# A change to a kernel

A Trainium2 kernel in Tile. Each change is traced through the code before it is run; then its result is given, and at the end why.

## The inputs

From the reference program:

~~~python
D_MODEL = 2048
BATCH = 1
SEQ = 256
DEPTH = 2
GRID_W = 64
CTX_LEN = 256
HEAD_DIM = 128
N_Q_HEADS = 8
N_KV_HEADS = 2
Q_PER_KV = N_Q_HEADS // N_KV_HEADS
ATTN_W = N_Q_HEADS * HEAD_DIM
KV_W = N_KV_HEADS * HEAD_DIM
Q_BLOCK = 128
ATTN_SCALE = HEAD_DIM ** -0.5
ROPE_THETA = 10000.0
AXIS_DIM = HEAD_DIM // 2
N_FREQ = AXIS_DIM // 2
CONV_CH = 1024
CONV_WIDTH = 31
CHUNK = 128
SGU_W = D_MODEL
SGU_GROUPS = 8
SGU_GW = SGU_W // SGU_GROUPS
EV_SPLITS = [KV_W, 2 * KV_W, 2 * KV_W + ATTN_W, 2 * KV_W + 2 * ATTN_W,
             2 * KV_W + 2 * ATTN_W + 2 * CONV_CH]
EV_IN = 2 * KV_W + 2 * ATTN_W + 3 * CONV_CH
EV_MIX = ATTN_W + CONV_CH
OD_IN = 3 * SGU_W
N_EVEN = (DEPTH + 1) // 2
N_ODD = DEPTH // 2
EPS = 1e-6
kernel_name = "hybrid_gqa_conformer_sgu_prefix_block"
_first_inputs = setup_inputs
_narrow_inputs = setup_inputs
~~~

The reference program's inputs, by name, type and shape:

~~~text
x: float32 [1, 256, 2048]
c: float32 [1, 2048]
ctx: float32 [1, 256, 2048]
c_ctx: float32 [2048]
ada_w: float32 [2, 2048, 6144]
ada_b: float32 [2, 6144]
norm_g: float32 [2, 2048]
ev_w_in: float32 [1, 2048, 5632]
ev_q_norm: float32 [1, 128]
ev_k_norm: float32 [1, 128]
ev_dw_w: float32 [1, 31, 1024]
ev_dw_b: float32 [1, 1024]
ev_ln_g: float32 [1, 1024]
ev_ln_b: float32 [1, 1024]
ev_w_out: float32 [1, 2048, 2048]
od_w_in: float32 [1, 2048, 6144]
od_ln_g: float32 [1, 2048]
od_ln_b: float32 [1, 2048]
od_ws: float32 [1, 8, 128, 128]
od_bs: float32 [1, 8, 128]
od_w_out: float32 [1, 2048, 2048]
final_g: float32 [2048]
~~~

## The kernel

This version passes the check below.

~~~python
import math
from contextlib import ExitStack, nullcontext
import numpy as np
import concourse.bass as bass
import concourse.tile as tile
from concourse import mybir
from concourse.masks import make_identity
from concourse._compat import with_exitstack
F32 = mybir.dt.float32
F32R = mybir.dt.float32r
AF = mybir.ActivationFunctionType
ALU = mybir.AluOpType
AX = mybir.AxisListType
D = 2048
NKB = 16
T = 256
EPS = 1e-6
HD = 128
NQ = 8
NKV = 2
CW = 31
PAD = 15
SMALL = {}
_off = 0
for _n, _w in (
    ("ada_b", 96), ("norm_g", 32), ("dw_w", 8 * CW), ("dw_b", 8), ("ln_g", 8), ("ln_b", 8),
    ("od_ln_g", 16), ("od_ln_b", 16), ("final_g", 16),
):
    SMALL[_n] = (_off, _w)
    _off += _w
SMALL_W = _off
BANKS = {"acc": "a", "S": "s", "conv": "m", "ada": "m", "cbp": "c"}
BUFS = {'a': 3, 's': 1, 'm': 3, 'c': 1}
ZG = ()
S0 = 3
TL = (1, 0, 2, 2)
L0 = 2
CR = 2
L1 = 2
P2 = 4
NF = 3
HTB = 3
MH = 0
MP = 8
RT = 2
NB = 13
PB = 5
AD = 3
WP = 1
PSC = 1
KVB = 4
ORD = 0
NL = 80
RW = 9
RS = 4
LA = 12
SA = 4
P0 = 30
P1 = 134
PACE = 1.4
PACEA = 1.25
GROUPS = ((0, 2), (2, 2), (4, 4), (8, 4), (12, 4))
G = len(GROUPS)
KVG = ((), (0,), (1,), (2,), (3,))
KVL = 0
BG = (1,)
G1 = 0
EX = (3, 1, 18, 4, 14, 18)
XTRA = (0, 0, 0, 6, 0)
TSET = ((0, 4096), (0, 5120), (1, 0), (1, 2048), (1, 1024), (1, 3072), (1, 4096), (1, 5120))
NBLK = [(0, kind * D + k0 * 128, n * 128) for k0, n in GROUPS for kind in range(2)]
NOFF, _n = {}, 0
for _l, _c, _w in NBLK:
    NOFF[_l, _c] = _n
    _n += D * _w // (128 * 1024)
@with_exitstack
def backbone_kernel(
    ctx: ExitStack,
    tc: tile.TileContext,
    xT_d: bass.AP,
    cT_d: bass.AP,
    rows_d: bass.AP,
    cs_d: bass.AP,
    ccol_d: bass.AP,
    small_d: bass.AP,
    ada_d: bass.AP,
    adat_d: bass.AP,
    crow_d: bass.AP,
    w_kv: bass.AP,
    w_q: bass.AP,
    w_gate: bass.AP,
    w_out0: bass.AP,
    w_v: bass.AP,
    w_uz: bass.AP,
    w_out1: bass.AP,
    wsT_d: bass.AP,
    out_d: bass.AP,
):
    nc = tc.nc
    con = ctx.enter_context(tc.tile_pool(name="con", bufs=1))
    ring = ctx.enter_context(tc.tile_pool(name="ring", bufs=3))
    big = ctx.enter_context(tc.tile_pool(name="big", bufs=NB))
    tmp = ctx.enter_context(tc.tile_pool(name="tmp", bufs=2))
    psum = ctx.enter_context(tc.tile_pool(name="psum", bufs=8, space=bass.MemoryType.PSUM))
    cnt = [0]
    def ld(dst, src):
        i = nc.sync.dma_start(dst, src)
        cnt[0] += 1
        return tc.keep_in_program_order(i) if cnt[0] <= NL else i
    def bank(name):
        tag = BANKS.get(name, "m")
        return psum.tile([128, 512], F32, tag=tag, name=name, bufs=BUFS[tag])
    def s8(name, shape=(8, T), dt=F32):
        return big.tile([128] + list(shape), dt, tag="s8", name=name)
    xh = [s8(f"xT{i}") for i in range(2)]
    ld(xh[0], xT_d[:, 0:8, :])
    ccol = tmp.tile([128, NKB, 32], F32, tag="P", name="ccol", bufs=PB)
    nc.gpsimd.memset(ccol, 0.0)
    cin = con.tile([128, NKB, 2], F32, name="cin")
    ld(cin, ccol_d)
    nc.scalar.activation(ccol[:, :, 0:2], cin, AF.Silu)
    crow = tmp.tile([4, 512], F32, tag="sg", name="crow", bufs=3)
    ld(crow, crow_d)
    nc.scalar.activation(crow, crow, AF.Silu)
    rows = con.tile([10, 128], F32, name="rows")
    ld(rows, rows_d)
    ld(xh[1], xT_d[:, 8:16, :])
    small = con.tile([128, SMALL_W], F32, name="small")
    ld(small, small_d)
    def sm(n, i=0, w=None):
        o, tot = SMALL[n]
        return small[:, o + i : o + i + (tot if w is None else w)]
    ident = con.tile([128, 128], F32, name="ident")
    make_identity(nc, ident)
    onesD = con.tile([128, 32], F32, name="onesD")
    nc.vector.memset(onesD, 1.0 / D)
    onesC = con.tile([128, 32], F32, name="onesC")
    nc.vector.memset(onesC, 1.0 / 1024)
    ones1 = con.tile([128, 128], F32, name="ones1")
    nc.vector.memset(ones1, 1.0)
    epsc = con.tile([128, 1], F32, name="epsc")
    nc.vector.memset(epsc, EPS)
    rowh = con.tile([10, 128], F32R, name="rowh")
    rowl = con.tile([10, 128], F32R, name="rowl")
    nc.vector.tensor_copy(rowh, rows)
    nc.vector.tensor_tensor(out=rowl, in0=rows, in1=rowh.bitcast(F32), op=ALU.subtract)
    sel = con.tile([10, 10], F32R, name="sel")
    nc.vector.tensor_copy(sel, ident[0:10, 0:10])
    def bcast(dst, n, hi=rowh, lo=rowl, k=10):
        nc.tensor.matmul(dst, sel[0:k, n : n + 1].broadcast_to([k, 128]), hi, start=True, stop=False)
        nc.tensor.matmul(dst, sel[0:k, n : n + 1].broadcast_to([k, 128]), lo, start=False, stop=True)
    cb = s8("cb", (2048,))
    crh = tmp.tile([4, 512], F32R, tag="sg", name="crh", bufs=3)
    crl = tmp.tile([4, 512], F32R, tag="sg", name="crl", bufs=3)
    nc.vector.tensor_copy(crh, crow)
    nc.vector.tensor_tensor(out=crl, in0=crow, in1=crh.bitcast(F32), op=ALU.subtract)
    for q in range(4):
        pb = bank("cb_p")
        bcast(pb, q, crh, crl, 4)
        nc.scalar.copy(cb[:, q * 512 : (q + 1) * 512], pb)
    q4 = con.tile([128, 128], F32, name="q4")
    nc.vector.memset(q4, 0.0)
    for g in range(4):
        nc.vector.memset(q4[32 * g : 32 * g + 1, :], 1.0)
    def colsum(p, ones, src, n, tot):
        g = n % 4
        nc.tensor.matmul(p[32 * g : 32 * g + 32, :T], ones, src, start=n < 4, stop=n >= tot - 4, tile_position=(0, 32 * g))
    def colsum_all(p):
        r = tmp.tile([128, T], F32, tag="adar", name="csum", bufs=1)
        nc.scalar.copy(r, p[:, :T])
        o = bank("csum_p")
        nc.tensor.matmul(o[:, :T], q4, r, start=True, stop=True)
        return o
    def colsum_rstd(p):
        r = tmp.tile([128, T], F32, tag="adar", name="csum", bufs=1)
        nc.scalar.copy(r, p[:, :T])
        o = bank("csum_p")
        for c in range(2):
            nc.tensor.matmul(o[:, c : c + 1], r[:, c * 128 : c * 128 + 128], q4[:, 0:1], start=True, stop=True)
        rs = tmp.tile([128, 2], F32, tag="rs", name="rs", bufs=2)
        rsqrt(rs, o[:, 0:2])
        o = bank("csum_b")
        for c in range(2):
            nc.tensor.matmul(o[:, c * 128 : c * 128 + 128], rs[:, c : c + 1].broadcast_to([128, 128]), ident,
                             start=True, stop=True)
        return o[:, :T]
    wrm = con.tile([128, 1], F32, name="wrm")
    def warm(func):
        tc.keep_in_program_order(nc.scalar.activation(wrm, epsc, func))
    def rsqrt(dst, src):
        nc.scalar.activation(dst, src, AF.Sqrt, bias=epsc)
        nc.vector.reciprocal(dst, dst)
    def xb(kb):
        return xh[kb // 8][:, kb % 8, :]
    crit = {}
    def after(key):
        return tc.issue_after(crit[key]) if key in crit else nullcontext()
    modv = [con.tile([128, 3, NKB], F32, name=f"modv{i}") for i in range(2)]
    modc = con.tile([128, 2, NKB], F32, name="modc")
    class Job:
        raw = None
        pool = False
    def adat_pair(l, ca, cb_):
        ja, jb = adat_jobs(l, ca), adat_jobs(l, cb_)
        return [j for u in range(4) for js in (ja, jb) for j in js[4 * u : 4 * u + 4]]
    cbq = {"q": None}
    def cb_part(q):
        if cbq["q"] != q:
            cbq["q"], cbq["t"] = q, bank("cbp")
            nc.vector.tensor_copy(cbq["t"], cb[:, q * 512 : (q + 1) * 512])
    def adat_jobs(l, c0):
        js = []
        n = TSET.index((l, c0))
        res = tmp.tile([128, 8, 4], F32, tag="adat", name="adat", bufs=2)
        order = range(4) if n // 2 % 2 == 0 else range(3, -1, -1)
        for u, q in enumerate(order):
            for t in range(4):
                jb = Job()
                jb.kind = "A"
                def load(jb=jb, t=t, q=q):
                    jb.raw = ring.tile([128, 2, 512], F32, tag="raw", name="traw", bufs=RW)
                    ld(jb.raw, adat_d[n, q, t].rearrange("p (a b) -> p a b", a=2))
                def mm(jb=jb, t=t, q=q, u=u):
                    cb_part(q)
                    with after("crit"):
                        for k in range(2):
                            nc.vector.scalar_tensor_tensor(
                                out=jb.raw[:, k, :], in0=jb.raw[:, k, :], scalar=1.0, in1=cbq["t"], op0=ALU.mult,
                                op1=ALU.mult, accum_out=res[:, 2 * t + k, q : q + 1])
                    if t == 3 and u == 3:
                        kind, k0 = c0 // D, (c0 % D) // 128
                        dst = modv[l][:, kind, k0 : k0 + 8]
                        nc.vector.tensor_reduce(out=dst, in_=res, axis=AX.X, op=ALU.add)
                        nc.vector.tensor_tensor(out=dst, in0=dst, in1=sm("ada_b", l * 48 + c0 // 128, 8), op=ALU.add)
                        if kind == 1:
                            nc.vector.scalar_tensor_tensor(out=dst, in0=dst, scalar=1.0,
                                                           in1=sm("norm_g", l * NKB + k0, 8), op0=ALU.add, op1=ALU.mult)
                jb.load, jb.split, jb.mm = load, lambda: None, mm
                js.append(jb)
        return js
    def adan_jobs(l, c0, cw, slot=1):
        js = []
        nk = slot * 1024 // cw
        w = max(128, cw // 4)
        nq = cw // w
        st8 = {}
        for u in range(NKB // nk):
            jb = Job()
            jb.kind = "A"
            def load(jb=jb, u=u):
                if slot == 2:
                    jb.raw = s8("braw", (nk, cw))
                else:
                    jb.raw = ring.tile([128, nk, cw], F32, tag="raw", name="araw", bufs=RW)
                n0 = NOFF[l, c0] + u * slot
                ld(jb.raw.rearrange("p a c -> p (a c)").rearrange("p (s x) -> p s x", s=slot),
                   ada_d[n0 : n0 + slot].rearrange("s p x -> p s x"))
            def mm(jb=jb, u=u):
                if u == 0:
                    st8["p"] = bank("ada")
                for a in range(nk):
                    kb = u * nk + a
                    for q in range(nq):
                        g = q + nq * (kb % (4 // nq))
                        nc.tensor.matmul(st8["p"][32 * g : 32 * g + 32, :w], ccol[:, kb, :],
                                         jb.raw[:, a, q * w : (q + 1) * w], start=kb < 4 // nq, stop=kb >= NKB - 4 // nq,
                                         tile_position=(0, 32 * g))
                if u == NKB // nk - 1:
                    ada_fin(l, c0, cw, st8["p"])
            jb.load, jb.split, jb.mm = load, lambda: None, mm
            js.append(jb)
        return js
    def ada_fin(l, c0, cw, p):
        w = max(128, cw // 4)
        nq, nb = cw // w, w // 128
        r = tmp.tile([128, 256], F32, tag="adar", name="adar", bufs=1)
        nc.scalar.copy(r[:, :w], p[:, :w])
        pt = bank("adat")
        for b in range(nb):
            nc.tensor.transpose(pt[:, b * 128 : (b + 1) * 128], r[:, b * 128 : (b + 1) * 128], ident)
        kind, k0 = c0 // D, (c0 % D) // 128
        for i in range(2 if l == 0 and kind < 2 else 1):
            dst = (modc if i else modv[l])[:, kind, k0 : k0 + nq * nb].rearrange("p (g b) -> p g b", b=nb)
            src = pt[:, : nb * 128].rearrange("p (b g x) -> p g b x", g=4, x=32)[:, :, :, i]
            prev = sm("ada_b", l * 48 + c0 // 128, nq * nb).rearrange("p (g b) -> p g b", b=nb)
            for k in range(4 // nq):
                nc.vector.tensor_tensor(out=dst, in0=src[:, k * nq : (k + 1) * nq], in1=prev, op=ALU.add)
                prev = dst
            if kind == 1:
                ng = sm("norm_g", l * NKB + k0, nq * nb).rearrange("p (g b) -> p g b", b=nb)
                nc.vector.scalar_tensor_tensor(out=dst, in0=dst, scalar=1.0, in1=ng, op0=ALU.add, op1=ALU.mult)
    def w_job(src, width, mmf, tot=1024):
        jb = Job()
        jb.kind = "W"
        def load():
            jb.raw = ring.tile([128, tot], F32, tag="raw", name="raw", bufs=RW)
            ld(jb.raw, src)
        def split():
            jb.hi = ring.tile([128, tot // width, width], F32R, tag="whi", name="whi", bufs=RS)
            jb.lo = ring.tile([128, tot // width, width], F32R, tag="wlo", name="wlo", bufs=RS)
            hv = jb.hi.rearrange("p a b -> p (a b)")
            with after("critA"):
                nc.scalar.activation(hv, jb.raw, AF.Copy)
            eng = nc.gpsimd if jb.pool else nc.vector
            with after("crit"):
                eng.tensor_tensor(out=jb.lo.rearrange("p a b -> p (a b)"), in0=jb.raw, in1=hv.bitcast(F32),
                                  op=ALU.subtract)
        jb.load, jb.split, jb.mm = load, split, lambda: mmf(jb)
        return jb
    def w_rows(jobs, src, kbs, h, post):
        accs = {}
        parts = [(kq, [kb % 4 for kb in kbs if kb // 4 == kq]) for kq in sorted({kb // 4 for kb in kbs})]
        for n, (kq, kts) in enumerate(parts):
            def mmf(jb, kq=kq, n=n, kts=kts):
                if n == 0:
                    accs["t"] = bank("acc")
                a = accs["t"]
                for kt in kts:
                    hh, hl = h(kq * 4 + kt)
                    k = kt - kts[0]
                    for b in range(2):
                        o = a[:, b * T : (b + 1) * T]
                        wh, wl = jb.hi[:, k, b * 128 : (b + 1) * 128], jb.lo[:, k, b * 128 : (b + 1) * 128]
                        end = n == len(parts) - 1 and kt == kts[-1]
                        nc.tensor.matmul(o, wh, hh, start=(n == 0 and kt == kts[0] and b == 0), stop=False,
                                         skip_group_check=True)
                        nc.tensor.matmul(o, wh, hl, start=False, stop=False, skip_group_check=True)
                        nc.tensor.matmul(o, wl, hh, start=False, stop=end, skip_group_check=True)
                if n == len(parts) - 1:
                    post(a)
            jobs.append(w_job(src[kq][:, kts[0] * 256 : (kts[-1] + 1) * 256], 256, mmf, len(kts) * 256))
    def w_cols(jobs, src_f, kbs, hs, post):
        parts = [(kp, [kb % 2 for kb in kbs if kb // 2 == kp]) for kp in sorted({kb // 2 for kb in kbs})]
        accs = {}
        for n, (kp, kts) in enumerate(parts):
            def mmf(jb, kp=kp, n=n, kts=kts):
                if n == 0:
                    for i in range(len(hs)):
                        accs[i] = bank("acc")
                for i, (h, ch) in enumerate(hs):
                    for k, kt in enumerate(kts):
                        hh, hl = h(kp * 2 + kt)
                        sl = slice(ch * 128, ch * 128 + 128)
                        s0 = n == 0 and k == 0
                        s1 = n == len(parts) - 1 and k == len(kts) - 1
                        nc.tensor.matmul(accs[i], hh[:, sl], jb.hi[:, k, :], start=s0, stop=False)
                        nc.tensor.matmul(accs[i], hh[:, sl], jb.lo[:, k, :], start=False, stop=False)
                        nc.tensor.matmul(accs[i], hl[:, sl], jb.hi[:, k, :], start=False, stop=s1)
                if n == len(parts) - 1:
                    for i in range(len(hs)):
                        post(i, accs[i])
            jobs.append(w_job(src_f(kp)[:, kts[0] * 512 : (kts[-1] + 1) * 512], 512, mmf, len(kts) * 512))
    def hook(fn):
        jb = Job()
        jb.kind = "H"
        jb.load = jb.split = lambda: None
        jb.mm = fn
        return jb
    def rms_rB(src_half, name):
        pr = bank("rms")
        for i in range(2):
            sq = s8("sq")
            nc.scalar.activation(sq, src_half[i], AF.Square)
            if i == 1:
                warm(AF.Sqrt)
            for k in range(8):
                colsum(pr, onesD, sq[:, k, :], i * 8 + k, 16)
        rB = tmp.tile([128, T], F32, tag="rB", name=name, bufs=2)
        nc.scalar.copy(rB, colsum_rstd(pr))
        return rB
    def split_act(src, hi, lo):
        st["critA"] = nc.scalar.activation(hi, src, AF.Copy).ins
        return nc.vector.tensor_tensor(out=lo, in0=src, in1=hi.bitcast(F32), op=ALU.subtract)
    def make_h(src_f, rB, shift, scale, hh, hl, kbs, m=8, rP=None, mh=0):
        prev = None
        for k0 in range(kbs[0], kbs[-1] + 1, 2):
            n = min(2, kbs[-1] + 1 - k0)
            t = tmp.tile([128, 2, T], F32, tag="ht", name="ht", bufs=HTB)
            r = rP if rP is not None and k0 < kbs[0] + MP else rB
            for k in range(n):
                kb = k0 + k
                with tc.issue_after(prev.ins) if prev is not None and k0 <= kbs[0] + mh and k == 0 else nullcontext():
                    prev = nc.vector.scalar_tensor_tensor(out=t[:, k, :], in0=src_f(kb, 1)[:, 0, :], scalar=scale[:, kb : kb + 1],
                                                          in1=r, op0=ALU.mult, op1=ALU.mult)
                hi = hh[:, kb % m, :]
                st["critA"] = nc.scalar.activation(hi, t[:, k, :], AF.Identity, bias=shift[:, kb : kb + 1]).ins
            for k in range(n):
                kb = k0 + k
                hi, lo = hh[:, kb % m, :], hl[:, kb % m, :]
                i = nc.vector.scalar_tensor_tensor(out=lo, in0=t[:, k, :], scalar=shift[:, kb : kb + 1], in1=hi.bitcast(F32),
                                                   op0=ALU.add, op1=ALU.subtract)
            if k0 <= kbs[0] + CR:
                crit["crit"], crit["critA"] = i.ins, st["critA"]
    side = {"attn": [], "conv": []}
    zT = {}
    gaT = s8("gaT")
    gbT = s8("gbT")
    h0 = {}
    at = {}
    cv = {}
    hc = {}
    st = {}
    def stats0():
        with tc.high_priority():
            st["rx"] = rms_rB(xh, "rB0")
    def load_ctx():
        st["cx"] = [s8(f"cT{i}") for i in range(2)]
        for i in range(2):
            ld(st["cx"][i], cT_d[:, i * 8 : (i + 1) * 8, :])
    def statsc():
        st["rc"] = rms_rB(st["cx"], "rBc")
    def prep_x(g):
        k0, n = GROUPS[g]
        if k0 % 4 == 0:
            st["h"] = s8("h0", (2, 4, T), F32R)
        h = st["h"]
        for kb in range(k0, k0 + n):
            h0[kb] = (h[:, 0, kb % 4, :], h[:, 1, kb % 4, :])
        make_h(lambda k, n: xh[k // 8][:, k % 8 : k % 8 + n, :], st["rx"], modv[0][:, 0], modv[0][:, 1], h[:, 0],
               h[:, 1], range(k0, k0 + n), 4)
    def prep_c(kq):
        h = s8("hc", (2, 4, T), F32R)
        for kb in range(kq * 4, kq * 4 + 4):
            hc[kb] = (h[:, 0, kb % 4, :], h[:, 1, kb % 4, :])
        make_h(lambda k, n: st["cx"][k // 8][:, k % 8 : k % 8 + n, :], st["rc"], modc[:, 0], modc[:, 1], h[:, 0], h[:, 1],
               range(kq * 4, kq * 4 + 4), 4)
    def hx(kb):
        return h0[kb]
    def hcx(kb):
        return hc[kb]
    def weave(a, b):
        out, n = [], 0
        for i, x in enumerate(a):
            out.append(x)
            want = (i + 1) * len(b) // len(a) // WP * WP
            out.extend(b[n:want])
            n = want
        return out + b[n:]
    def ada_group(g):
        k0, n = GROUPS[g]
        slot = 2 if g in BG else 1
        return weave(adan_jobs(0, k0 * 128, n * 128, slot), adan_jobs(0, D + k0 * 128, n * 128, slot))
    def part(dst, a, g, prev=None):
        if g == 0:
            nc.scalar.copy(dst, a)
        else:
            nc.vector.tensor_tensor(out=dst, in0=a, in1=dst if prev is None else prev, op=ALU.add)
    turns = []
    def two_steps(first, second):
        side["attn"].append(first)
        if turns:
            side["attn"].append(turns.pop(0))
        turns.append(second)
    def kv_part(kqs):
        js = [hook(lambda kq=kq: prep_c(kq)) for kq in kqs]
        last = kqs[-1] == 3
        for cg in range(2):
            accs = {}
            for kq in kqs:
                def mmf(jb, cg=cg, kq=kq, accs=accs):
                    for i, h in enumerate((hx, hcx)):
                        if kq == kqs[0]:
                            accs[i] = bank("acc")
                        for k in range(4):
                            hh, hl = h(kq * 4 + k)
                            for c in range(2):
                                o = accs[i][:, c * 256 : (c + 1) * 256]
                                sl = slice(c * 128, c * 128 + 128)
                                end = kq == kqs[-1] and k == 3
                                nc.tensor.matmul(o, hh[:, sl], jb.hi[:, k, :], start=kq == kqs[0] and k == 0 and c == 0,
                                                 stop=False, skip_group_check=True)
                                nc.tensor.matmul(o, hh[:, sl], jb.lo[:, k, :], start=False, stop=False,
                                                 skip_group_check=True)
                                nc.tensor.matmul(o, hl[:, sl], jb.hi[:, k, :], start=False, stop=end,
                                                 skip_group_check=True)
                        if kq == kqs[-1]:
                            if "kv" not in at:
                                at["kv"] = s8("kv_sb", (4, 512))
                            part(at["kv"][:, 2 * i : 2 * i + 2, cg * 256 : (cg + 1) * 256],
                                 accs[i].rearrange("p (a b) -> p a b", a=2), kqs[0])
                            if cg == 0 and last:
                                for c in (2 * i, 2 * i + 1):
                                    two_steps(lambda c=c: rope_k(c), lambda c=c: turn_k(c))
                js.append(w_job(w_kv[cg, kq], 256, mmf))
        return js
    def q_part():
        segs = []
        for cg in range(2):
            js = []
            def post(i, a, cg=cg):
                rope_q(i, cg, a)
                side["attn"].append(lambda: turn_q(i, cg))
            w_cols(js, lambda kp, cg=cg: w_q[cg, kp], range(16), [(hx, 0), (hx, 1)], post)
            segs.append(js)
        return segs
    def z_part(which, g=None):
        js = []
        kbs = range(16) if g is None else range(GROUPS[g][0], sum(GROUPS[g]))
        for i in range(4):
            cg = (0 if which == 0 else 12) + i
            def post(a, i=i):
                if which not in zT:
                    zT[which] = s8(f"z{which}T")
                d = zT[which][:, 2 * i : 2 * i + 2, :].rearrange("p a b -> p (a b)")
                if g is None:
                    nc.scalar.activation(d, a, AF.Silu)
                else:
                    part(d, a, g)
                    if g == G - 1:
                        nc.scalar.activation(d, d, AF.Silu)
            w_rows(js, w_gate[cg], kbs, hx, post)
        return js
    TAPS = [PAD] + [t for t in range(CW) if t != PAD]
    def conv_taps(i, t0, t1):
        if i % 2 == 0 and t0 == 0:
            cv[f"p{i // 2}"] = bank("conv")
        p = cv[f"p{i // 2}"]
        for n in range(t0, t1):
            t = TAPS[n]
            w = sm("dw_w", i * CW + t, 1)
            a, b = max(0, PAD - t), min(T, T + PAD - t)
            o = p[:, (i % 2) * T + a : (i % 2) * T + b]
            y = cv["g"][:, i, a + t - PAD : b + t - PAD]
            if n == 0:
                nc.vector.tensor_scalar(out=o, in0=y, scalar1=w, scalar2=sm("dw_b", i, 1), op0=ALU.mult, op1=ALU.add)
            else:
                nc.vector.scalar_tensor_tensor(out=o, in0=y, scalar=w, in1=o, op0=ALU.mult, op1=ALU.add)
        if i % 2 == 1 and t1 == CW:
            cv["y"] = cv["g"]
            nc.scalar.copy(cv["y"][:, i - 1 : i + 1, :].rearrange("p a b -> p (a b)"), p)
    def conv_stats():
        pm = bank("cmean")
        for b in range(8):
            colsum(pm, onesC, cv["y"][:, b, :], b, 8)
        pm = colsum_all(pm)
        pv = bank("cvar")
        for p in range(4):
            y = cv["y"][:, 2 * p : 2 * p + 2, :]
            nc.vector.tensor_tensor(out=y, in0=y, in1=pm[:, :T].unsqueeze(1).broadcast_to([128, 2, T]),
                                    op=ALU.subtract)
            sq = tmp.tile([128, 2, T], F32, tag="sg", name="csq", bufs=3)
            nc.scalar.activation(sq, y, AF.Square)
            for b in range(2):
                colsum(pv, onesC, sq[:, b, :], 2 * p + b, 8)
        warm(AF.Sqrt)
        cv["r"] = colsum_rstd(pv)
        warm(AF.Silu)
        cv["h"] = (s8("mBh", dt=F32R), s8("mBl", dt=F32R))
    def conv_fin(p):
        s = slice(p * 2, p * 2 + 2)
        y = bank("cfin").rearrange("p (a b) -> p a b", a=2)
        nc.vector.tensor_tensor(out=y, in0=cv["y"][:, s, :], in1=cv["r"].unsqueeze(1).broadcast_to([128, 2, T]), op=ALU.mult)
        for b in range(2):
            i = p * 2 + b
            nc.scalar.activation(y[:, b, :], y[:, b, :], AF.Silu, bias=sm("ln_b", i, 1), scale=sm("ln_g", i, 1))
        nc.vector.tensor_tensor(out=y, in0=y, in1=zT[1][:, s, :], op=ALU.mult)
        split_act(y, cv["h"][0][:, s, :], cv["h"][1][:, s, :])
    def glu_part(g):
        js = []
        last = g == G - 1
        kbs = range(GROUPS[g][0], sum(GROUPS[g]))
        for i in range(4):
            da = gaT[:, 2 * i : 2 * i + 2, :].rearrange("p a b -> p (a b)")
            db = gbT[:, 2 * i : 2 * i + 2, :].rearrange("p a b -> p (a b)")
            def post_a(a, i=i, da=da):
                part(da, a, g)
            def post_b(a, i=i, da=da, db=db):
                part(a if last else db, a, g, db)
                if last:
                    cv["g"] = gaT
                    nc.scalar.activation(a, a, AF.Sigmoid)
                    nc.vector.tensor_tensor(out=da, in0=a, in1=da, op=ALU.mult)
                    for b in (2 * i, 2 * i + 1):
                        for t0 in range(0, CW, 4):
                            side["conv"].append(lambda b=b, t0=t0: conv_taps(b, t0, min(CW, t0 + 4)))
            w_rows(js, w_gate[4 + i], kbs, hx, post_a)
            w_rows(js, w_gate[8 + i], kbs, hx, post_b)
        return js
    knb = con.tile([128, 128], F32, name="knb")
    rtab = {}
    def rope_tables():
        cs = tmp.tile([128, 2, 128], F32, tag="sg", name="cs", bufs=3)
        ld(cs, cs_d)
        qnb = tmp.tile([128, 128], F32, tag="sqj", name="qnb", bufs=1)
        for n, dst in enumerate((qnb, knb)):
            pb = bank("qnb_p")
            bcast(pb[:, :128], n)
            nc.scalar.copy(dst, pb[:, :128])
        for nm, g in (("q", qnb), ("k", knb)):
            tt = tmp.tile([128, 2, 4, 64], F32, tag="P", name=f"rt_{nm}", bufs=PB)
            rtab[nm] = tt
            for c in range(2):
                co, si = (cs[:, n, c * 64 : c * 64 + 64] for n in range(2))
                for n, (gg, t) in enumerate(((0, co), (1, si), (0, si), (1, co))):
                    nc.vector.tensor_tensor(out=tt[:, c, n, :], in0=g[:, gg * 64 : gg * 64 + 64], in1=t, op=ALU.mult)
    def rope(dst, src, nm, c, nh, eng, t1, t2):
        def tb(n):
            return rtab[nm][:, c, n : n + 1, :].broadcast_to([128, nh, 64])
        e, o = src[:, :, 0:64], src[:, :, 64:128]
        eng.tensor_tensor(out=t1, in0=e, in1=tb(0), op=ALU.mult)
        eng.tensor_tensor(out=t2, in0=o, in1=tb(1), op=ALU.mult)
        eng.tensor_tensor(out=dst[:, :, 0:64], in0=t1, in1=t2, op=ALU.subtract)
        eng.tensor_tensor(out=t1, in0=e, in1=tb(2), op=ALU.mult)
        eng.tensor_tensor(out=t2, in0=o, in1=tb(3), op=ALU.mult)
        eng.tensor_tensor(out=dst[:, :, 64:128], in0=t1, in1=t2, op=ALU.add)
    def head_rstd(src, n, name, mul=None):
        ssq = tmp.tile([128, n], F32, tag=name, name=name, bufs=4)
        for h in range(n):
            junk = tmp.tile([128, 128], F32, tag="sqj", name="sqj", bufs=1)
            nc.scalar.activation(junk, src[:, h * 128 : (h + 1) * 128], AF.Square, scale=HD ** -0.5,
                                 accum_out=ssq[:, h : h + 1])
        rsqrt(ssq, ssq)
        if mul is not None:
            nc.vector.tensor_scalar(out=ssq, in0=ssq, scalar1=mul, scalar2=None, op0=ALU.mult)
        return ssq
    def rope_k(i):
        if "kT" not in at:
            at["kT"] = con.tile([128, NKV, 512], F32, name="kT")
        src = at["kv"][:, i, 0:256]
        r = head_rstd(src, 2, "kss")
        kr = tmp.tile([128, 2, 128], F32, tag="kr", name="kr", bufs=2)
        for h in range(2):
            nc.scalar.activation(at["kv"][:, i, h * 128 : (h + 1) * 128], at["kv"][:, i, h * 128 : (h + 1) * 128],
                                 AF.Copy, scale=r[:, h : h + 1])
        s3 = src.rearrange("p (h d) -> p h d", h=2)
        if i < 2:
            t1 = tmp.tile([128, 2, 64], F32, tag="rp1", name="rp1", bufs=1)
            t2 = tmp.tile([128, 2, 64], F32, tag="rp2", name="rp2", bufs=1)
            rope(kr, s3, "k", i, 2, nc.gpsimd, t1, t2)
        else:
            nc.gpsimd.tensor_tensor(out=kr, in0=s3, in1=knb.unsqueeze(1).broadcast_to([128, 2, 128]), op=ALU.mult)
        at["kr", i] = kr
    def turn_k(i):
        kr = at.pop(("kr", i))
        pt = bank("ktp")
        for h in range(2):
            nc.tensor.transpose(pt[:, h * 128 : (h + 1) * 128], kr[:, h, :], ident)
        nc.scalar.copy(at["kT"][:, :, i * 128 : (i + 1) * 128], pt[:, :256].rearrange("p (h k) -> p h k", h=2))
    def rope_q(i, cg, src):
        if "qT" not in at:
            at["qT"] = s8("qT", (NQ, T))
            at["rq"] = {}
        at["rq"][i, cg] = head_rstd(src, 4, "qss", HD ** -0.5)
        qr = tmp.tile([128, 4, 128], F32, tag="P", name="qr", bufs=PB)
        t1 = bank("rp")[:, :256].rearrange("p (h d) -> p h d", h=4)
        t2 = tmp.tile([128, 4, 64], F32, tag="rp2", name="rp2", bufs=1)
        rope(qr, src.rearrange("p (h d) -> p h d", h=4), "q", i, 4, nc.vector, t1, t2)
        at["qr", i, cg] = qr
    def turn_q(i, cg):
        qr = at.pop(("qr", i, cg))
        pt = bank("qtp")
        for h in range(4):
            nc.tensor.transpose(pt[:, h * 128 : (h + 1) * 128], qr[:, h, :], ident)
        nc.scalar.copy(at["qT"][:, cg * 4 : cg * 4 + 4, i * 128 : (i + 1) * 128],
                       pt.rearrange("p (h k) -> p h k", h=4))
    def attn_head(kvh, c, hq):
        h = kvh * 4 + hq
        S = bank("S" if hq % 2 == 0 else "acc")
        nc.tensor.matmul(S, at["qT"][:, h, c * 128 : (c + 1) * 128], at["kT"][:, kvh, :], start=True, stop=True)
        mx = tmp.tile([128, 4], F32, tag="mx", name="mx", bufs=4)
        rq = at["rq"][c, kvh][:, hq : hq + 1]
        nc.vector.tensor_reduce(out=mx[:, 0:1], in_=S, axis=AX.X, op=ALU.max)
        nc.vector.tensor_scalar(out=mx[:, 1:2], in0=mx[:, 0:1], scalar1=rq, scalar2=-1.0, op0=ALU.mult, op1=ALU.mult)
        P = tmp.tile([128, 512], F32, tag="P", name="P", bufs=PB)
        nc.scalar.activation(P, S, AF.Exp, bias=mx[:, 1:2], scale=rq, accum_out=mx[:, 2:3])
        nc.vector.reciprocal(mx[:, 3:4], mx[:, 2:3])
        if PSC:
            nc.scalar.activation(P, P, AF.Copy, scale=mx[:, 3:4])
        else:
            nc.vector.tensor_scalar(out=P, in0=P, scalar1=mx[:, 3:4], scalar2=None, op0=ALU.mult)
        at["P", kvh, c, hq] = P
    def attn_tr(kvh, c, hq):
        if hq % 2 == 0:
            at["PT"] = tmp.tile([128, 4, 2, 128], F32, tag="PT", name="PT", bufs=2)
        P = at.pop(("P", kvh, c, hq))
        pt = bank("ptp")
        for kc in range(4):
            nc.tensor.transpose(pt[:, kc * 128 : (kc + 1) * 128], P[:, kc * 128 : (kc + 1) * 128], ident)
        nc.scalar.copy(at["PT"][:, :, hq % 2, :], pt.rearrange("p (c q) -> p c q", c=4))
    ungated = []
    def attn_pv(kvh, c, hq):
        if "mix" not in at:
            at["mix"] = s8("mixA")
        o = bank("O")[:, :256]
        for kc in range(4):
            nc.tensor.matmul(o, at["kv"][:, kc, 256 + kvh * 128 : 384 + kvh * 128],
                             at["PT"][:, kc, :, :].rearrange("p h q -> p (h q)"), start=kc == 0, stop=kc == 3)
        s = slice(kvh * 4 + hq - 1, kvh * 4 + hq + 1)
        t = slice(c * 128, c * 128 + 128)
        o = o.rearrange("p (h q) -> p h q", h=2)
        if "za" in st:
            nc.vector.tensor_tensor(out=at["mix"][:, s, t], in0=o, in1=zT[0][:, s, t], op=ALU.mult)
        else:
            nc.scalar.copy(at["mix"][:, s, t], o)
            ungated.append((s, t))
    def attn_gate():
        for s, t in ungated:
            nc.vector.tensor_tensor(out=at["mix"][:, s, t], in0=at["mix"][:, s, t], in1=zT[0][:, s, t], op=ALU.mult)
    def attn_fin(kvh):
        if kvh == 0:
            at["h"] = (s8("mAh", dt=F32R), s8("mAl", dt=F32R))
        s = slice(kvh * 4, kvh * 4 + 4)
        split_act(at["mix"][:, s, :], at["h"][0][:, s, :], at["h"][1][:, s, :])
    def attn_steps():
        out, half = [], 0
        todo = [(kvh, c, hq) for kvh in range(NKV) for c in range(2) for hq in range(4)]
        for n in range(len(todo) + AD):
            if n == len(todo) // 2:
                half = len(out)
            if n < len(todo):
                out.append(lambda n=n: attn_head(*todo[n]))
            if n >= AD:
                out.append(lambda n=n: attn_tr(*todo[n - AD]))
                if (n - AD) % 2 == 1:
                    out.append(lambda n=n: attn_pv(*todo[n - AD]))
        out.append(("za", attn_gate))
        out += [lambda: attn_fin(0), lambda: attn_fin(1)]
        return out[:half], out[half:]
    def hm(kb):
        a, b = (at if kb < 8 else cv)["h"]
        return a[:, kb % 8, :], b[:, kb % 8, :]
    def out_part(w, l, h, fin, kbs, last):
        segs = []
        for cg in range(8):
            js = []
            def post(a, cg=cg):
                for b in range(2):
                    kb = 2 * cg + b
                    nc.vector.scalar_tensor_tensor(out=xb(kb), in0=a[:, b * T : (b + 1) * T],
                                                   scalar=modv[l][:, 2, kb : kb + 1], in1=xb(kb), op0=ALU.mult,
                                                   op1=ALU.add)
                if last:
                    fin(cg)
            w_rows(js, w[cg], kbs, h, post)
            segs += js
        return segs
    l1 = {}
    def rms_acc(key):
        def fin(cg):
            if cg == 0:
                l1[key] = bank("rms1")
            sq = tmp.tile([128, 2, T], F32, tag="sg", name="sq2", bufs=3)
            s = slice((2 * cg) % 8, (2 * cg) % 8 + 2)
            nc.scalar.activation(sq, xh[cg // 4][:, s, :], AF.Square)
            if key == "r2" and cg < 7:
                for kb in (2 * cg, 2 * cg + 1):
                    nc.scalar.activation(xb(kb), xb(kb), AF.Copy, scale=sm("final_g", kb, 1))
            if cg == 6:
                warm(AF.Sqrt)
            for b in range(2):
                colsum(l1[key], onesD, sq[:, b, :], 2 * cg + b, 16)
        return fin
    def prep1(g):
        rP = None
        if g == 0:
            rP = colsum_rstd(l1["r1"])
            l1["rB"] = tmp.tile([128, T], F32, tag="rB", name="rB1", bufs=2)
            l1["h"] = {}
            if MP < 8:
                nc.scalar.copy(l1["rB"], rP)
        l1["h"][g] = (s8("h1h", dt=F32R), s8("h1l", dt=F32R))
        make_h(lambda k, n: xh[k // 8][:, k % 8 : k % 8 + n, :], l1["rB"], modv[1][:, 0], modv[1][:, 1], *l1["h"][g],
               range(g * 8, g * 8 + 8), rP=rP, mh=MH if g == 0 else 0)
        if g == 0 and MP >= 8:
            nc.scalar.copy(l1["rB"], rP)
    def h1(kb):
        a, b = l1["h"][kb // 8]
        return a[:, kb % 8, :], b[:, kb % 8, :]
    def v_part(g):
        js = []
        for cg in range(4):
            def post(i, a, cg=cg):
                if g == 0:
                    if cg == 0:
                        l1[f"v{i}"] = s8(f"v{i}", (2048,))
                        l1[f"st{i}"] = con.tile([128, 4, 6], F32, name=f"bst{i}")
                    nc.scalar.copy(l1[f"v{i}"][:, cg * 512 : (cg + 1) * 512], a)
                    return
                vs = l1[f"v{i}"][:, cg * 512 : (cg + 1) * 512]
                nc.vector.tensor_tensor(out=vs, in0=a, in1=vs, op=ALU.add)
                nc.scalar.activation(vs, vs, AF.Gelu_apprx_tanh)
                nc.vector.bn_stats(l1[f"st{i}"][:, cg, :], vs)
                if cg == 3:
                    mv = con.tile([128, 4], F32, name=f"mv{i}")
                    nc.vector.bn_aggr(mv[:, 0:2], l1[f"st{i}"])
                    rsqrt(mv[:, 2:3], mv[:, 1:2])
                    nc.vector.tensor_scalar(out=mv[:, 3:4], in0=mv[:, 0:1], scalar1=mv[:, 2:3], scalar2=-1.0,
                                            op0=ALU.mult, op1=ALU.mult)
                    v = l1[f"v{i}"]
                    nc.scalar.activation(v, v, AF.Identity, bias=mv[:, 3:4], scale=mv[:, 2:3])
            w_cols(js, lambda kp, cg=cg: w_v[cg, kp], range(g * 8, g * 8 + 8), [(h1, 0), (h1, 1)], post)
        return js
    def sgu_const():
        wsT = s8("wsT", (8, 128))
        ld(wsT, wsT_d)
        l1["wsT"] = wsT
        brs = s8("brs", (2, 8, 128))
        bsB, rsB = brs[:, 0], brs[:, 1]
        for j in range(2):
            pb = bank("bs_p")
            for g in range(4):
                bcast(pb[:, g * 128 : (g + 1) * 128], 2 + j * 4 + g)
            nc.scalar.copy(bsB[:, j * 4 : j * 4 + 4, :].rearrange("p a b -> p (a b)"), pb)
            pr = bank("rsum")
            nc.tensor.matmul(pr, ones1, wsT[:, j * 4 : j * 4 + 4, :].rearrange("p a b -> p (a b)"), start=True,
                             stop=True)
            nc.scalar.copy(rsB[:, j * 4 : j * 4 + 4, :].rearrange("p a b -> p (a b)"), pr)
        l1["bsB"], l1["rsB"] = bsB, rsB
    def sgu(i):
        pm = bank("sgu")
        for b in range(2):
            blk = 2 * i + b
            for c in range(2):
                nc.tensor.matmul(pm[:, b * T + c * 128 : b * T + (c + 1) * 128],
                                 l1[f"v{c}"][:, blk * 128 : (blk + 1) * 128], l1["wsT"][:, i, :], start=True, stop=True)
        mx = tmp.tile([128, 2, T], F32, tag="sg", name="mixed", bufs=3)
        for b in range(2):
            blk = 2 * i + b
            bt = tmp.tile([128, 1, 128], F32, tag="bt", name="bt")
            nc.vector.scalar_tensor_tensor(out=bt, in0=l1["rsB"][:, i : i + 1, :], scalar=sm("od_ln_b", blk, 1),
                                           in1=l1["bsB"][:, i : i + 1, :], op0=ALU.mult, op1=ALU.add)
            nc.vector.scalar_tensor_tensor(
                out=mx[:, b, :].rearrange("p (c t) -> p c t", c=2),
                in0=pm[:, b * T : (b + 1) * T].rearrange("p (c t) -> p c t", c=2), scalar=sm("od_ln_g", blk, 1),
                in1=bt.broadcast_to([128, 2, 128]), op0=ALU.mult, op1=ALU.add)
        m = l1[f"m{i // 4}"][:, (2 * i) % 8 : (2 * i) % 8 + 2, :]
        nc.vector.tensor_tensor(out=m, in0=m, in1=mx, op=ALU.mult)
    def u_part(g):
        js = []
        for i in range(8):
            def post(a, i=i):
                if g == 0 and i % 4 == 0:
                    l1[f"m{i // 4}"] = s8(f"m{i // 4}")
                m = l1[f"m{i // 4}"][:, (2 * i) % 8 : (2 * i) % 8 + 2, :].rearrange("p a b -> p (a b)")
                part(m, a, g)
                if g == 1:
                    nc.scalar.activation(m, m, AF.Gelu_apprx_tanh)
                    sgu(i)
            w_rows(js, w_uz[i], range(g * 8, g * 8 + 8), h1, post)
        return js
    def z1_part():
        js = []
        for i in range(8):
            def post(a, i=i):
                if i % 4 == 0:
                    l1[f"mh{i // 4}"] = (s8("m1h", dt=F32R), s8("m1l", dt=F32R))
                zb = tmp.tile([128, 2, T], F32, tag="sg", name="zb", bufs=3)
                nc.scalar.activation(zb.rearrange("p a b -> p (a b)"), a, AF.Silu)
                s = slice((2 * i) % 8, (2 * i) % 8 + 2)
                m = l1[f"m{i // 4}"][:, s, :]
                nc.vector.tensor_tensor(out=m, in0=m, in1=zb, op=ALU.mult)
                hi, lo = l1[f"mh{i // 4}"]
                split_act(m, hi[:, s, :], lo[:, s, :])
            w_rows(js, w_uz[8 + i], range(16), h1, post)
        return js
    def hm1(kb):
        a, b = l1[f"mh{kb // 8}"]
        return a[:, kb % 8, :], b[:, kb % 8, :]
    def final():
        rB = colsum_rstd(l1["r2"])
        for k in range(0, 16, 2):
            o = xh[k // 8][:, k % 8 : k % 8 + 2, :]
            if k < 14:
                nc.vector.tensor_tensor(out=o, in0=o, in1=rB.unsqueeze(1).broadcast_to([128, 2, T]), op=ALU.mult)
            else:
                for b in range(2):
                    nc.vector.scalar_tensor_tensor(out=o[:, b, :], in0=o[:, b, :], scalar=sm("final_g", k + b, 1),
                                                   in1=rB, op0=ALU.mult, op1=ALU.mult)
            nc.sync.dma_start(out_d[:, k : k + 2, :], o)
    def need(key):
        jb = hook(lambda: drain(key))
        jb.key = key
        return jb
    def drain(key, n=None):
        k = 0
        while side[key] and (n is None or k < n):
            s = side[key].pop(0)
            (s[1] if isinstance(s, tuple) else s)()
            k += 1
    g0 = ada_group(0)
    plan = g0[:S0] + [hook(stats0)] + g0[S0:] + [hook(lambda: prep_x(0))]
    gate0 = adat_pair(0, 2 * D, 2 * D + 1024)
    ada1 = adat_pair(1, 0, D)
    extra = gate0 + ada1 if ORD == 0 else (ada1 + gate0 if ORD == 1 else weave(gate0, ada1))
    for g in range(G):
        body = glu_part(g)
        if g == 0:
            early = body[:NF]
        if g == KVL:
            body = [hook(load_ctx)] + body + [hook(statsc)]
        if KVG[g]:
            kvp = kv_part(KVG[g])
            body = kvp + body if KVB == 0 else body[:KVB] + kvp + body[KVB:]
        for w in ZG:
            body += z_part(w, g)
        if g == RT:
            body = [hook(rope_tables)] + body
        if g < G - 1:
            more, extra = extra[: XTRA[g]], extra[XTRA[g] :]
            m = len(body) - TL[g]
            plan += weave(body[:m], ada_group(g + 1) + more) + [hook(lambda g=g: prep_x(g + 1))] + body[m:]
    za_ready = hook(lambda: st.__setitem__("za", True))
    conv_tail = hook(lambda: side["conv"].extend([conv_stats] + [lambda p=p: conv_fin(p) for p in range(4)]))
    o0a = out_part(w_out0, 0, hm, None, range(8), False)
    o0b = out_part(w_out0, 0, hm, rms_acc("r1"), range(8, 16), True)
    heads = attn_steps()
    kv = [[hook(lambda n=n: side["attn"].extend((turns if n == 0 else []) + heads[n]))] for n in range(2)]
    za, (qa, qb) = z_part(0), q_part()
    segs = [body, qa + kv[0] + za[:4] + qb, kv[1] + za[4:] + [za_ready], z_part(1) + [conv_tail], [need("attn")] + o0a, [need("conv")] + o0b]
    for seg, n in zip(segs, EX):
        plan += weave(seg, extra[:n])
        extra = extra[n:]
    assert not extra
    s1 = out_part(w_out1, 1, hm1, rms_acc("r2"), range(16), True)
    gate1 = adat_pair(1, 2 * D, 2 * D + 1024)
    ada1b = adat_pair(1, 1024, D + 1024)
    plan += [hook(lambda: prep1(0)), hook(sgu_const)]
    first = v_part(0) + u_part(0)
    plan += first[:L0] + weave(first[L0:-L1], ada1b + gate1[:G1]) + [hook(lambda: prep1(1))] + first[-L1:]
    plan += weave(v_part(1) + u_part(1) + z1_part(), gate1[G1:])
    plan += s1 + [hook(final)]
    nw = 0
    for j in plan:
        if j.kind == "W":
            j.pool = P0 <= nw < P1 and nw % 4 < P2
            nw += 1
    work = [j for j in plan if j.kind != "H"]
    pos = {id(j): n for n, j in enumerate(work)}
    lorder = [j for j in g0[:-1]] + early + [g0[-1]]
    lorder += [j for j in work if not any(j is x for x in lorder)]
    deadline, n = {}, 0
    for j in plan:
        if j.kind == "H":
            if hasattr(j, "key"):
                deadline[j.key] = n
        else:
            n += 1
    wi = [sum(j.kind == "W" for j in work[:n]) for n in range(len(work))]
    nl = ns = 0
    for j in plan:
        if j.kind == "H":
            j.mm()
            continue
        p = pos[id(j)]
        while nl < len(work) and nl < p + LA:
            lorder[nl].load()
            nl += 1
        if j is g0[-1]:
            for x in early:
                x.split()
        while ns < nl and wi[ns] < wi[p] + SA and (ns < len(g0) or p >= len(g0)):
            if not any(work[ns] is x for x in early):
                work[ns].split()
            ns += 1
        j.mm()
        if j.kind == "W":
            for key in ("attn", "conv"):
                ahead = [n for k, n in deadline.items() if k == key and n > p]
                left = sum(x.kind == "W" for x in work[p + 1 : ahead[0]]) if ahead else 0
                for _ in range(math.ceil((PACEA if key == "attn" else PACE) * len(side[key]) / max(1, left))):
                    if side[key] and isinstance(side[key][0], tuple) and side[key][0][0] == "za" and "za" not in st:
                        break
                    drain(key, 1)
def _rows4(w):
    k, c = w.shape
    return np.ascontiguousarray(
        w.reshape(k // 512, 4, 128, c // 256, 256).transpose(3, 0, 2, 1, 4).reshape(c // 256, k // 512, 128, 1024))
def _rows2(w):
    k, c = w.shape
    return np.ascontiguousarray(
        w.reshape(k // 256, 2, 128, c // 512, 512).transpose(3, 0, 2, 1, 4).reshape(c // 512, k // 256, 128, 1024))
def _cols(v):
    return np.ascontiguousarray(v.reshape(-1, 128).T)
def _layout(i):
    f = np.float32
    a = {n: np.asarray(v) for n, v in i.items()}
    halves = np.concatenate([np.arange(0, HD, 2), np.arange(1, HD, 2)])
    perm = np.arange(5632)
    for base, n in ((0, NKV), (512, NQ)):
        for h in range(n):
            perm[base + h * HD : base + (h + 1) * HD] = base + h * HD + halves
    w_in = a["ev_w_in"][0][:, perm]
    t = np.arange(T)
    inv = np.power(10000.0, np.arange(32) * (-2.0 / 64))
    ang = np.concatenate([(t // 64)[:, None] * inv, (t % 64)[:, None] * inv], axis=-1).astype(f)
    cos, sin = np.cos(ang).astype(f), np.sin(ang).astype(f)
    def tok(x):
        return x.reshape(2, 128, 64).transpose(1, 0, 2).reshape(128, 128)
    parts = {
        "ada_b": _cols(a["ada_b"]), "norm_g": _cols(a["norm_g"]),
        "dw_w": a["ev_dw_w"][0].reshape(CW, 8, 128).transpose(2, 1, 0).reshape(128, 8 * CW),
        "dw_b": _cols(a["ev_dw_b"][0]), "ln_g": _cols(a["ev_ln_g"][0]), "ln_b": _cols(a["ev_ln_b"][0]),
        "od_ln_g": _cols(a["od_ln_g"][0]), "od_ln_b": _cols(a["od_ln_b"][0]), "final_g": _cols(a["final_g"]),
    }
    small = np.concatenate([parts[n] for n in SMALL], axis=1).astype(f, copy=False)
    rows = np.concatenate([a["ev_q_norm"][0][halves][None], a["ev_k_norm"][0][halves][None], a["od_bs"][0]])
    ccol = np.stack([a["c"][0].reshape(NKB, 128).T, a["c_ctx"].reshape(NKB, 128).T], axis=-1)
    def xt(x):
        return np.ascontiguousarray(x.T.reshape(NKB, 128, T).transpose(1, 0, 2))
    od = a["od_w_in"][0]
    return {
        "xT": xt(a["x"][0]), "cT": xt(a["ctx"][0]), "rows": np.ascontiguousarray(rows),
        "cs": np.stack([tok(cos), tok(sin)], axis=1),
        "ccol": np.ascontiguousarray(ccol), "small": np.ascontiguousarray(small),
        "ada": np.concatenate([a["ada_w"][l][:, c : c + w].reshape(-1, 1024 // w, 128, w).transpose(0, 2, 1, 3).reshape(-1, 128, 1024)
                               for l, c, w in NBLK]),
        "adat": np.stack([a["ada_w"][l][:, c : c + 1024].T.reshape(4, 2, 128, 4, 512).transpose(3, 0, 2, 1, 4).reshape(4, 4, 128, 1024)
                          for l, c in TSET]),
        "crow": a["c"].reshape(4, 512),
        "w_kv": _rows4(w_in[:, :512]), "w_q": _rows2(w_in[:, 512:1536]), "w_gate": _rows4(w_in[:, 1536:]), "w_out0": _rows4(a["ev_w_out"][0]),
        "w_v": _rows2(od[:, 2048:4096]),
        "w_uz": _rows4(np.concatenate([od[:, :2048], od[:, 4096:]], axis=1)),
        "w_out1": _rows4(a["od_w_out"][0]),
        "wsT": np.ascontiguousarray(a["od_ws"][0].transpose(2, 0, 1)),
    }
def kernel(**inputs):
    import concourse.bacc as bacc
    from concourse.bass_utils import run_bass_kernel_spmd
    arrays = _layout(inputs)
    nc = bacc.Bacc("TRN2", target_bir_lowering=False, num_devices=1, dynamic_dma_scratch_size=2048)
    args = [nc.dram_tensor(n, v.shape, mybir.dt.from_np(v.dtype), kind="ExternalInput").ap()
            for n, v in arrays.items()]
    args.append(nc.dram_tensor("out_0_dram", (128, NKB, T), F32, kind="ExternalOutput").ap())
    with tile.TileContext(nc, schedule_with_timeline_sim=True) as tc:
        backbone_kernel(tc, *args)
    r = run_bass_kernel_spmd(nc, [arrays], core_ids=[0])
    o = r.results[0]["out_0_dram"]
    return np.ascontiguousarray(np.asarray(o).transpose(1, 0, 2).reshape(D, T).T)[None]
~~~

## The check

Each version is built for the chip and then run in the instruction-level simulator with its race detector on. The run must end, and the outputs must be finite and agree with the reference within bounds. A version can fail by a data race, a semaphore race, a deadlock, NaN or inf, wrong values, a read of memory that it has not written, or a refusal by the build. The simulator fills memory that was never written with NaN and refuses most reads of bytes that still belong to an earlier tile. Tile gives a tile its slot at its first write; tiles of one tag take their slots in the order in which the code first writes them, while other ready work may be reordered; a deadlock over slots is found when the kernel is built.

## Change 1, to the kernel above

~~~diff
--- before.py
+++ after.py
@@ -29,8 +29,8 @@
     SMALL[_n] = (_off, _w)
     _off += _w
 SMALL_W = _off
-BANKS = {"acc": "a", "S": "s", "conv": "m", "ada": "m", "cbp": "c"}
-BUFS = {'a': 3, 's': 1, 'm': 3, 'c': 1}
+BANKS = {"acc": "a", "S": "s", "conv": "v", "ada0": "v", "ada1": "s", "cbp": "c", "cvar": "v", "cfin": "v", "rms1": "s"}
+BUFS = {"a": 3, "s": 1, "v": 1, "m": 2, "c": 1}
 ZG = ()
 S0 = 3
 TL = (1, 0, 2, 2)
@@ -257,7 +257,7 @@
                    ada_d[n0 : n0 + slot].rearrange("s p x -> p s x"))
             def mm(jb=jb, u=u):
                 if u == 0:
-                    st8["p"] = bank("ada")
+                    st8["p"] = bank(f"ada{c0 // D}")
                 for a in range(nk):
                     kb = u * nk + a
                     for q in range(nq):
~~~

### Trace

1. Hunks.
- Hunk 1: PSUM tags are remapped. "conv", "ada0", "cvar", "cfin" go to new tag "v" (1 slot); "ada1" and "rms1" join "S" on "s" (1 slot); "m" drops from 3 to 2 slots.
- Hunk 2: the adan accumulator is named `ada0` (c0 < D) or `ada1` (c0 ≥ D).

2. Space: 3+1+1+2+1 = 8 banks, as before (3+1+3+1). Each tile is [128,512] fp32, one bank. `c0 // D` is 0 or 1 in `ada_group`, so both names are keys of BANKS.

3. `ada0`/`ada1`. `weave` interleaves the two job lists, so both accumulators are open together, one in "v", one in "s". Each is released by `nc.scalar.copy(r[:, :w], p[:, :w])` in `ada_fin`, which then takes "adat" in "m", released by DVE adds. Group g+1 opens after group g's `ada_fin`. All five groups end before the first "S" or "conv". One slot each suffices.

4. "m" with 2 slots in `rms_rB`. `pr` (rms) is released by the copy into `r`; `csum_p` is released by `rsqrt`; `csum_b` takes pr's slot and is released by the copy to `rB`. Peak is 2. With ada gone from "m", `stats0` inside g0 and `statsc` fit.

5. Attention temporaries in "m": qnb_p, ktp, qtp, ptp, O are each read by the next copy or multiply. "rp" (t1) is released at the end of `rope`, with its source in "a" and t2 in SBUF. None is held while two further "m" tiles are requested.

6. "conv" in "v". `p0` opens at `conv_taps(0,0,4)` and is released by the copy at i=1, t1=31; `p1` opens at i=2 afterwards, and so on to `p3` (i=6,7). The `side["conv"]` list is drained in order, so the DVE write to p(n+1) waits on an earlier ACT copy only. No cycle.

7. `conv_stats`. Does `pm` survive with two slots? cmean takes m slot A, released by the copy in `colsum_all`; `csum_p` (now `pm`) takes B and is read by four subtracts. `cvar` takes "v" after p3's copy, which precedes all of `conv_stats`. `colsum_rstd(pv)`: the copy releases cvar; `csum_p` takes A; `csum_b` waits for B (released by the last subtract) or A (released by `rsqrt`). All those releases come earlier in program order.

8. `cv["r"]` (csum_b) stays live in "m" until `conv_fin(3)`'s first multiply. `cfin` is now in "v": cfin p waits for cfin p−1's `split_act` reads. Meanwhile one "m" slot remains. Who asks for it? `conv_tail` ends segment 4; `need("attn")` opens segment 5 and drains the remaining attention steps before any W job drains `conv_stats`. After that, o0a uses only "acc" and "cbp". `need("conv")` finishes conv_fin before o0b. No other "m" request falls inside the window.

9. "rms1" in "s". First request is `fin(0)` in o0b, after all eight even-head "S" tiles were consumed by Exp. l1["r1"] is released by the copy in `colsum_rstd` in `prep1(0)`. r2 opens in s1, long after, and is released in `final`. Sequential use.

10. `prep1(0)`: `csum_p` then `csum_b` = rP; MP=8 keeps rP live through `make_h` and the copy to rB1. `sgu_const` follows: bs_p and rsum, each released by its copy, share the other slot while rP is live. Does ACT wait circularly? The copy releasing rP is traced before those copies; `make_h` needs only xb, modv[1], "ht" and s8 slots, none depending on bs_p. "sgu" tiles are released by the DVE ops within `sgu(i)`. `final` needs two "m" slots and has both.

11. Written bits on reused banks. colsum and adan groups start each quadrant with `start=True` (n<4; kb<4//nq, covering g=0..3 for nq=2 and nq=4). The Trainium skill's "PSUM — Partial Sum Buffer" states that such a start clears the bits of that bank and the quadrants written, so leftover DVE data from conv in "v" is overwritten. Reads stay within written columns: `p[:, :w]`, `p[:, :T]`; cfin and conv (centre tap first, full width) write all 512 columns before reading.

12. Slot order with reordering: within "v" the first writes run ada0 ×5, conv ×4, cvar, cfin ×4; within "s" ada1 ×5, S ×8, rms1 ×2. Each predecessor's release depends only on work traced before the successor's first write. Priorities and `issue_after` edges point to earlier instructions; `high_priority` in stats0 touches only "m" and s8.

13. Weighing: no overflow, stale read or value change was found; the residual risk is a scheduling deadlock from the tighter "m". The riskiest access is `cv["r"]` held in "m" across four cfin tiles, closed by `"cfin": "v"` together with `[need("attn")] + o0a`. The forecast is a pass.

Verdict before the run: it passes the check (chance of passing: 85 in 100).

### Result

The version deadlocked.

~~~text
DeadlockException: Deadlock detected!
Tile qr_3501 (needed by I-3506, InstTensorTensor from kernel.py::602) is waiting for a slot of tag 'P' of pool 'tmp' (bufs=5); all of that tag's slots are held by P_3283, P_3314, P_3374, P_3463, rt_q_1120.
Tile ptp_3532 (needed by I-3533, InstMatmult from kernel.py::678) is waiting for a slot of tag 'm' of pool 'psum' (bufs=2); all of that tag's slots are held by rp_3502, rp_3523.
Tile rp2_3524 (needed by I-3526, InstTensorTensor from kernel.py::601) is waiting for a slot of tag 'rp2' (without tag= or offset=, a tile's tag is its name) of pool 'tmp' (bufs=1); all of that tag's slots are held by rp2_3503.
Tile whi_3814 (needed by I-3816, InstActivation from kernel.py::303) is waiting for a slot of tag 'whi' (without tag= or offset=, a tile's tag is its name) of pool 'ring' (bufs=4); all of that tag's slots are held by whi_3602, whi_3655, whi_3705, whi_3763.
Tile acc_3771 (needed by I-3772, InstMatmult from kernel.py::325) is waiting for a slot of tag 'a' of pool 'psum' (bufs=3); all of that tag's slots are held by acc_3264, acc_3265, acc_3640.
Tile cbp_5273 (needed by I-5274, InstTensorCopy from kernel.py::210) is waiting for a slot of tag 'c' of pool 'psum' (bufs=1); all of that tag's slots are held by cbp_4148.
Tile traw_4096 (needed by I-4097, InstDMACopy from kernel.py::107) is waiting for a slot of tag 'raw' of pool 'ring' (bufs=9); all of that tag's slots are held by raw_3715, raw_3769, raw_3868, raw_3880, raw_3987, raw_4034, raw_4042, raw_4084, raw_4092.
If the tiles on a line above must be live at the same time, raise bufs= for their tag or give some of them another tag.
  line 1024, in kernel: with tile.TileContext(nc, schedule_with_timeline_sim=True) as tc:
~~~

## Trying a fix

The message has `qr_3501` waiting for tag 'P', whose five slots hold `rt_q_1120` and four `P` tiles, and `ptp_3532` waiting for tag 'm', held by `rp_3502` and `rp_3523`. Both `rope_q` calls of a `q_part` post run before the drain that traces `attn_tr`. The first write of `t1 = bank("rp")` needs no `qr`, so both `rp` tiles take 'm' while `qr_3501` waits. Each `rp` ends only after its rope has written `qr`; that needs a `P` freed; that needs `ptp_3532`; that needs 'm'. Step 5 checked `rp` alone and missed the wait on `qr`. Three slots left one for `ptp`; `'m': 2` set the cycle off. A repair must keep `rp` out of 'm'. Tag 's' suits: earlier `S` tiles end in heads already traced, whereas 'v' holds conv tiles open.

~~~diff
--- before.py
+++ after.py
@@ -30,5 +30,5 @@
     _off += _w
 SMALL_W = _off
-BANKS = {"acc": "a", "S": "s", "conv": "v", "ada0": "v", "ada1": "s", "cbp": "c", "cvar": "v", "cfin": "v", "rms1": "s"}
+BANKS = {"acc": "a", "S": "s", "rp": "s", "conv": "v", "ada0": "v", "ada1": "s", "cbp": "c", "cvar": "v", "cfin": "v", "rms1": "s"}
 BUFS = {"a": 3, "s": 1, "v": 1, "m": 2, "c": 1}
 ZG = ()
~~~

With 'm' free of `rp`, `ptp_3532` runs and frees a `P` slot for `qr_3501`; the first rope ends and the second takes 's'. Its `qr` needs the next transpose, which does not read the `S` tile queued behind it in 's'. The total stays at eight banks. The new risk is that this transpose must pass the waiting `S` matmul on TensorE; a later shortage in 'm' around `conv_stats` may also have been hidden. Both look unlikely. Chance of passing: 83 in 100.

The patched version passed the check.

The build and check now complete with `rp` in tag "s", so the cycle is gone; the patched version was not run on a chip. The patch cures the fault for the check. It gives up overlap: a later even head's `S` waits for both ropes. "A repair must keep `rp` out of 'm'" is too strong: a larger `PB`, space permitting, would let both `qr` tiles be written. "Three slots left one for `ptp`" is too simple: the passing kernel has `conv` in 'm' as well, so an open conv tile could hold the third slot until its copy, which needs no `qr`.

## Why change 1 failed

The rule comes from the check's description and the message: a slot is taken at first write, in code order per tag, and its tile holds it. It is held until the tile's last access. A tile that takes its slot early can therefore hold it while its own last reader waits on another tag. In the passing kernel the same lines were protected by `'m': 3`: its third bank could come free for the transpose.

On a chip. The build stops while the instructions are being ordered, so no program exists and nothing reaches a chip.

The trace in hindsight. Step 5 went wrong: "None is held while two further "m" tiles are requested." It assumed that `rope` can always finish, and never counted tag "P", which `qr` shares with `P` and `rt_q` at `bufs=PB`.

The printed code shows the overlap. `qa + kv[0] + za[:4] + qb` drains `heads[0]` during `qb`, `AD = 3` allows four live `P` tiles, and `w_cols` posts both ropes together. The message confirms that the posts fall on the four-`P` moment: it lists four `P` tiles and both `rp` tiles as holding slots while `qr_3501` waits.

Step 12 tested release order for "v" and "s" only and left out "m", the tag that shrank. Its statement that `high_priority` in stats0 touches only "m" and s8 is also false, though it did not decide this run: `rms_rB` takes "adar", "rs" and "rB" too. Step 13 named a deadlock from "m" as residual risk but placed the riskiest access at `cv["r"]`. The bank and head counts in steps 2 and 9 hold. The run of the patched version showed no second fault behind the first.

To carry over. When a tag loses slots or gains tiles, list its tiles in first-write order and follow each tile's last reader to the slots of other tags that it needs, at their fullest moment. If such a slot is freed only through a later tile of the changed tag, count whether that later tile still gets a slot.
